# Four-layer transformer with mixed attention forms, memory keys and squared-ReLU MLPs

A Trainium2 kernel in raw Bass, and a series of changes to it. Each change is traced through the code, then its result is given.

The kernel runs a list of projection, attention, output and MLP stages, and the tensor, scalar and vector engines walk the list in the same order. Weights stream through a ring of eight tiles: the scalar engine writes the high part `w_hi`, GpSimd writes the remainder `w_lo`, and the tensor engine makes three passes over high and low parts. Outside attention, the eight PSUM tensors serve as two sets of four banks chosen by `group % 2`, so one group accumulates while the other set is read out. Semaphores carry the order: `s_used` returns ring slots, `s_free` counts bank reads, `s_hlo` counts finished low parts of activations, and `s_tra` and `s_trv` count copies of transposed heads. A last group that has heads is finished during the following stage as its `carry`.

## The inputs

The reference program's inputs, by name, type and shape:

~~~text
x: float32 [1, 512, 1024]
g_mix: float32 [2, 1024]
g_mlp: float32 [2, 1024]
w_in_even: float32 [1, 1024, 2304]
a_q_gain: float32 [1, 64]
a_k_gain: float32 [1, 64]
b_q_gain: float32 [1, 64]
b_k_gain: float32 [1, 64]
b_sinks: float32 [1, 8]
w_out_even: float32 [1, 1024, 1024]
w_in_odd: float32 [1, 1024, 3088]
b_forget: float32 [1, 16]
c_q_gain: float32 [1, 64]
c_k_gain: float32 [1, 64]
w_out_odd: float32 [1, 1024, 1024]
w_up: float32 [2, 1024, 4096]
w_down: float32 [2, 4096, 1024]
mem_2: float32 [1, 256, 1024]
norm_mix_2: float32 [2, 1024]
norm_mlp_2: float32 [2, 1024]
a_w_in_2: float32 [1, 1024, 2560]
a_conv_2: float32 [1, 3, 768]
b_w_q_2: float32 [1, 1024, 1024]
b_q_norm_2: float32 [1, 64]
b_lam_2: float32 [1, 4, 64]
b_subln_2: float32 [1, 128]
kv_norm_2: float32 [1024]
w_kv_2: float32 [1024, 1536]
k_norm_2: float32 [64]
mem_norm_2: float32 [1024]
w_mem_kv_2: float32 [2, 1024, 512]
mem_q_norm_2: float32 [2, 64]
mem_k_norm_2: float32 [2, 64]
w_o_2: float32 [2, 1024, 1024]
w_up_2: float32 [2, 1024, 4096]
w_down_2: float32 [2, 4096, 1024]
~~~

## The kernel

This version passes the check below. Parts that the changes do not touch are left out, as marked.

~~~python
import numpy as np
import concourse.bass as bass
from concourse import mybir
from contextlib import ExitStack
F32 = mybir.dt.float32
F32R = mybir.dt.float32r
BF16 = mybir.dt.bfloat16
ALU = mybir.AluOpType
ACT = mybir.ActivationFunctionType
AX = mybir.AxisListType
P = 128
D = 1024
SEQ = 512
MEM = 256
FF = 4096
KT = D // P
TB = SEQ // P
HD = 64
TILE = 512
EPS = 1e-6
SUBLN_EPS = 1e-5
BIG = 1e30
LAM_INIT = 0.8 - 0.6 * float(np.exp(-0.3 * 1))
RING = 8
PAIRS = 4
HALVES = 2
HID = FF // HALVES // P
C_IDENT, C_MEAN, C_DELTA, C_LOGW, C_WIN, C_TRI, C_CAUSAL, C_CHUNK, C_COS, C_SIN = (
    0, 128, 256, 768, 1280, 1536, 2048, 2176, 2304, 2336)
C_ALL = 2368
V_GAIN = {n: 8 * i for i, n in enumerate(
    ["mix0", "mix1", "mlp0", "mlp1", "mixb0", "mixb1", "mlpb0", "mlpb1", "kv", "mem"])}
V_CONV = 80
V_SUB = 98
V_HEAD = {n: 99 + HD * i for i, n in enumerate(
    ["aq", "ak", "bq", "bk", "cq", "ck", "dq", "dk", "mq0", "mq1", "mk0", "mk1"])}
V_SINK = 99 + 12 * HD
V_FORGET = V_SINK + 8
V_LAM = V_FORGET + 16
V_ALL = V_LAM + 256
DILATIONS = ((128, 1), (512, 4), (2048, 16))
# ... lines 42 to 63 left out
class Group:
    def __init__(self, form, width=TILE, heads=0, gains=(), rope=0, qk=(), scale=1.0, v=None, t=None):
        self.form = form
        self.width = width
        self.slots = 8 if width == TILE else 4
        self.heads = heads
        self.gains = gains
        self.rope = rope
        self.qk = qk
        self.scale = scale
        self.v = v
        self.t = t
class Stage:
    def __init__(self, kind, **kw):
        self.kind = kind
        self.norm = kw.get("norm")
        self.groups = kw.get("groups", [])
        self.mem = kw.get("mem", False)
        self.rbc = kw.get("rbc", False)
        self.forget = kw.get("forget", False)
        self.heads = kw.get("heads", [])
        self.diff = kw.get("diff", False)
        self.z = kw.get("z", 0)
        self.last = kw.get("last", False)
# ... lines 88 to 101 left out
MLP_TILES = 64
MLP_GROUPS = 6
TURN = dict(tile=MLP_TILES, group=MLP_GROUPS, free=24, stat=1, var=1, hid=HID, bc=1,
            rn=1)
def build(nc, w_all, w_f, x_t, mem_t, consts_d, vecs_d, out_t):
    ctx = ExitStack()
    with ctx:
        def sb(name, shape, dt=F32, where=ctx):
            return where.enter_context(nc.sbuf_tensor(name, shape, dt))
        def sem(name):
            return ctx.enter_context(nc.semaphore(name))
# ... lines 113 to 168 left out
        ps = [ctx.enter_context(nc.psum_tensor(f"ps{i}", [P, 512], F32)) for i in range(8)]
# ... lines 170 to 219 left out
        def tiles(tensor, first, n):
            return [tensor[:, first + j, :] for j in range(n)]
        def v_to(first):
            return lambda b, w: vN[:, b, first:first + w]
        ATT = -(HD ** -0.5)
        stages = []
        stages.append(Stage("proj", norm="mem", mem=True, groups=[
            Group("N", heads=4, gains=((0, 4, f"mk{l}"),), qk=[mem_kT[:, l, c, :] for c in range(2)],
                  v=(lambda l: lambda b, w: mem_v[:, l, b, :])(l)) for l in range(2)]))
        stages.append(Stage("proj", norm="mix0", groups=[
            Group("N", heads=8, gains=((0, 8, "aq"),), qk=tiles(qT, 0, 4), scale=ATT),
            Group("N", heads=8, gains=((0, 8, "ak"),), qk=tiles(kT, 0, 4)),
            Group("N", heads=8, gains=((0, 8, "bq"),), qk=tiles(qT, 4, 4), scale=ATT),
            Group("N", width=256, heads=2, gains=((0, 2, "bk"),), qk=tiles(kT, 4, 1), v=v_to(512)),
            Group("N", v=v_to(0))]))
        def rows(tensor, tile, base):
            return tensor[base:base + HD, tile, :]
# ... lines 237 to 239 left out
        def v_from(tensor, first, width=HD):
            return lambda j: tensor[:, j, first:first + width]
# ... lines 242 to 249 left out
        stages.append(Stage("mlp", norm="mlp0"))
        stages.append(Stage("proj", norm="mix1", forget=True, groups=[
            Group("N", heads=8, gains=((0, 8, "cq"),), qk=tiles(qT, 0, 4), scale=ATT),
            Group("N", heads=8, gains=((0, 8, "cq"),), qk=tiles(qT, 4, 4), scale=ATT),
            Group("N", heads=8, gains=((0, 8, "ck"),), qk=tiles(kT, 0, 4)),
            Group("N", heads=8, gains=((0, 8, "ck"),), qk=tiles(kT, 4, 4)),
            Group("N", v=v_to(0)), Group("N", v=v_to(512))]))
        stages.append(Stage("attn", heads=[
            Head([rows(qT, h // 2, HD * (h % 2))], [rows(kT, h // 2, HD * (h % 2))], causal,
                 v_from(vN, HD * h), h // 2, HD * (h % 2), mask=causal_b, forget=h) for h in range(16)]))
        stages.append(Stage("out"))
        stages.append(Stage("mlp", norm="mlp1"))
        def memory_heads(layer):
            return [Head([rows(qT, 6 + h // 2, HD * (h % 2))],
                         [mem_kT[HD * (h % 2):HD * (h % 2) + HD, layer, h // 2, :]], [(0, 2)] * TB,
                         (lambda l, h: lambda j: mem_v[:, l, j, HD * h:HD * h + HD])(layer, h),
                         6 + h // 2, HD * (h % 2)) for h in range(4)]
        c_t = [("c", j) for j in range(6)] + [("h", j) for j in range(6)] + [("b", j) for j in range(6)]
        stages.append(Stage("proj", norm="mixb0", rbc=True, groups=[
            Group("T", t=c_t[0:4]),
            Group("N", width=256, heads=4, gains=((0, 4, "mq0"),), qk=tiles(qT, 6, 2), scale=ATT),
            Group("T", t=c_t[4:8]), Group("T", t=c_t[8:12]),
            Group("T", t=c_t[12:16]), Group("T", width=256, t=c_t[16:18])]))
        stages.append(Stage("attn", heads=memory_heads(0), z=6))
        stages.append(Stage("out"))
        stages.append(Stage("mlp", norm="mlpb0"))
        stages.append(Stage("proj", norm="mixb1", groups=[
            Group("N", heads=8, gains=((0, 8, "dq"),), rope=8, qk=tiles(qT, 0, 4), scale=ATT),
            Group("N", heads=8, gains=((0, 4, "dq"), (4, 4, "mq1")), rope=4, qk=tiles(qT, 4, 4), scale=ATT)]))
        stages.append(Stage("proj", norm="kv", groups=[
            Group("N", heads=8, gains=((0, 8, "dk"),), rope=8, qk=tiles(kT, 0, 4)),
            Group("N", heads=4, gains=((0, 4, "dk"),), rope=4, qk=tiles(kT, 4, 2),
                  v=lambda b, w: vD[:, b, 0:w]),
            Group("N", v=lambda b, w: vD[:, b, 256:256 + w])]))
        stages.append(Stage("attn", diff=True, heads=[
            Head([rows(qT, 3 * n + h // 2, HD * (h % 2)) for n in range(2)],
                 [rows(kT, 3 * n + h // 2, HD * (h % 2)) for n in range(2)], causal,
                 v_from(vD, P * h, P), piece=h, mask=chunk_b) for h in range(6)] + memory_heads(1)))
        stages.append(Stage("out"))
        stages.append(Stage("mlp", norm="mlpb1", last=True))
        at = dict(tile=0, group=0, free=0, hin=0, sq=0, stat=0, var=0, bc=0, t=0, tra=0, trv=0, rn=0,
                  sm=0, unit=0, head=0, pt=0, pta=0, ptv=0, hid=0, tr=0)
        carry = None
        x_free = 0
        for n, s in enumerate(stages):
            s.prev, s.next = (stages[n - 1] if n else None), (stages[n + 1] if n + 1 < len(stages) else None)
            s.at = dict(at)
            s.carry = carry
            s.x_free = x_free
            s.h_free = 0 if n < 2 else at["tile"] - (32 if s.prev.kind == "mlp" else 0)
            if s.norm:
                at["hin"] += 8
                at["sq"] += 8
            if carry:
                carry.sq0 = at["sq"]
                at["sq"] += carry.blocks
                carry = None
            if s.kind == "proj":
                at["stat"] += 1
                at["rn"] += 1
                at["var"] += 1
                at["bc"] += s.rbc
                for g in s.groups:
                    g.blocks = (len(g.t) if g.form == "T" else 2 if s.mem else TB)
                    g.tile0, g.grp, g.free0, g.var, g.t0 = at["tile"], at["group"], at["free"], at["var"], at["t"]
                    g.tra0, g.trv0, g.sq0, g.tr0 = at["tra"], at["trv"], at["sq"], at["tr"]
                    g.end = g.tile0 + g.slots
                    at["tile"] += g.slots
                    at["group"] += 1
                    at["free"] += g.blocks
                    if g.heads:
                        if g is s.groups[-1]:
                            carry = g
                        else:
                            at["sq"] += g.blocks
                        at["var"] += 1
                        at["t"] += 1
                        at["tr"] += 1
                        at["tra"] += (len(g.qk) + 1) // 2
                        at["trv"] += len(g.qk) // 2
                assert not carry or stages[n + 1].kind == "proj"
            elif s.kind == "attn":
                for place, h in enumerate(s.heads):
                    h.sm0, h.unit0, h.idx, h.pt0 = at["sm"], at["unit"], at["head"], at["pt"]
                    h.copied = []
                    for j in range(len(h.queries)):
                        at["pt"] += 1
                        at["ptv" if j % 2 else "pta"] += 1
                        h.copied.append((s_ptv, at["ptv"]) if j % 2 else (s_pta, at["pta"]))
                    at["sm"] += TB * len(h.qs)
                    at["unit"] += TB
                    at["head"] += 1
                    if h.piece is None and h.base:
                        at["hin"] += 1
                        h.hin = at["hin"] + min(place + 2, s.z)
                at["hin"] += s.z
                if s.diff:
                    at["sq"] += 6
                    at["var"] += 1
            elif s.kind == "out":
                if s.prev.diff:
                    at["hin"] += 6
                    at["tr"] += 6
                at["tile"] += 16
                at["group"] += 2
                at["free"] += 8
            else:
                for k, d in TURN.items():
                    if k in at:
                        at[k] += HALVES * d
            if s.kind in ("out", "mlp"):
                x_free = at["free"]
        TOTAL = at["tile"]
        LOADED = TOTAL + 8
        assert LOADED == w_all.shape[0] * 2, (LOADED, w_all.shape)
        class Order:
            def __init__(self, eng, step):
                self.eng, self.step, self.n, self.last = eng, step, {}, None
            def do(self, ins, signal=None):
                self.last = signal or self.step
                ins.then_inc(self.last, 1)
                self.n[id(self.last)] = self.n.get(id(self.last), 0) + 1
            def sync(self):
                self.eng.wait_ge(self.last, self.n[id(self.last)])
# ... lines 374 to 394 left out
        def _(pool):
            def low(slot, ready):
                pool.wait_ge(s_whi, ready)
                nc.gpsimd.tensor_tensor(w_lo[:, slot], stage_w[:, slot // 2, slot % 2],
                                        w_hi[:, slot].bitcast(F32), ALU.subtract).then_inc(s_wlo, 1)
            whole = LOADED // RING
            with pool.Fori(0, whole) as c:
                for j in range(RING):
                    low(j, c * RING + (j + 1))
            for j in range(LOADED - whole * RING):
                low(j, whole * RING + j + 1)
        @block.tensor
        def _(pe):
            mm = nc.tensor.matmul
            passes = ((0, 0), (0, 1), (1, 0))
            def bank(group, b):
                return ps[4 * (group % 2) + b]
            def wait_weights(n, i=None, d=0):
                pe.wait_ge(s_wlo, n + 1 if i is None else i * d + (n + 1))
            def group_mm(s, g, k, slot, part, first, last):
                w = (w_hi, w_lo)
                h = (hid_hi, hid_lo) if s.mem else (h_hi, h_lo)
                ins = None
                for b in range(g.blocks):
                    out = bank(g.grp, b)
                    for n, (a, m) in enumerate(passes):
                        st, en = first and n == 0, last and n == 2
                        if g.form == "T":
                            ins = mm(out[:, :], w[a][:, slot, part * 256 + b * P:part * 256 + b * P + P],
                                     h[m][:, k, :], start=st, stop=en)
                        else:
                            ins = mm(out[:, 0:g.width], h[a][:, k, b * P:(b + 1) * P],
                                     w[m][:, slot, part * 256:part * 256 + g.width], start=st, stop=en)
                return ins
            def stat_mm(s, to):
                ins = None
                for b in range(2 if s.mem else TB):
                    ins = mm(to[:, b:b + 1], ssum[:, b * P:(b + 1) * P], mean_w[:, 0:1], start=True, stop=True)
                ins.then_inc(s_stat, 1)
            def bc_mm(to):
                for b in range(TB):
                    ins = mm(to[:, b * P:(b + 1) * P], mean_w, rms_bc[:, b * P:(b + 1) * P],
                             start=True, stop=True)
                ins.then_inc(s_bc, 1)
            def transposes(g):
                pe.wait_ge(s_t, g.t0 + 1)
                pe.wait_ge(s_free, g.free0 + g.blocks)
                for c in range(len(g.qk)):
                    for b in range(g.blocks):
                        ins = nc.tensor.transpose(bank(g.grp, c)[:, b * P:(b + 1) * P],
                                                  tn[:, g.grp % 2, b, c * P:(c + 1) * P], ident)
                ins.then_inc(s_tr, 1)
            def proj(s):
                A = s.at
                other = s.groups[0].grp + 1
                for gi, g in enumerate(s.groups):
                    prev = s.groups[gi - 1] if gi else s.carry
                    before = (s.groups[gi - 2] if gi > 1 else s.carry if gi else
                              s.prev.groups[-2] if s.carry else None)
                    need = g.free0 - (prev.blocks if prev else 4 if s.prev else 0)
                    if need:
                        pe.wait_ge(s_free, need)
                    if gi == 1:
                        pe.wait_ge(s_rn, A["rn"] + 1)
                        if s.rbc:
                            pe.wait_ge(s_rbc, A["bc"] + 1)
                        if s.forget:
                            pe.wait_ge(s_fabs, 1)
                    if before and before.heads:
                        pe.wait_ge(s_tra, before.tra0 + (len(before.qk) + 1) // 2)
                        if len(before.qk) > 1:
                            pe.wait_ge(s_trv, before.trv0 + len(before.qk) // 2)
                    parts = TILE // g.width
                    for j in range(g.slots):
                        wait_weights(g.tile0 + j)
                        for part in range(parts):
                            k = j * parts + part
                            if gi == 0:
                                pe.wait_ge(s_hlo, A["hin"] + k + 1)
                            ins = group_mm(s, g, k, (g.tile0 + j) % RING, part, k == 0, k == KT - 1)
                        ins.then_inc(s_used, 1)
                        if gi == 0 and j == g.slots * 3 // 4 - 1:
                            pe.wait_ge(s_sqc, A["sq"] + 8)
                            if s.prev:
                                pe.wait_ge(s_free, g.free0)
                            stat_mm(s, bank(other, 0))
                        if gi and prev.heads and j == g.slots * 3 // 4 - 1:
                            transposes(prev)
                        if s.forget and gi == 5 and j == 5:
                            pe.wait_ge(s_flog, 1)
                            pe.wait_ge(s_free, g.free0)
                            for b in range(TB):
                                cm = mm(bank(g.grp + 1, 0)[0:16, b * P:SEQ], fl[:, b * 16:(b + 1) * 16],
                                        cst[:, C_TRI:C_TRI + SEQ - b * P], start=b == 0, stop=b == TB - 1)
                            cm.then_inc(s_cmm, 1)
                    if gi == 0 and s.rbc:
                        pe.wait_ge(s_diag, A["bc"] + 1)
                        bc_mm(bank(other, 1))
                    if gi == 0 and s.forget:
                        pe.wait_ge(s_wf, 1)
                        for b in range(TB):
                            for k in range(KT):
                                for n, (a, m) in enumerate(passes):
                                    fm = mm(bank(other, 2)[:, b * 16:(b + 1) * 16],
                                            (h_hi, h_lo)[a][:, k, b * P:(b + 1) * P],
                                            (wf_hi, wf_lo)[m][:, k * 16:(k + 1) * 16],
                                            start=k == 0 and n == 0, stop=k == KT - 1 and n == 2)
                        fm.then_inc(s_fmm, 1)
                    if gi == 0 and s.carry:
                        pe.wait_ge(s_rn, A["rn"] + 1)
                        transposes(s.carry)
            def attention(s):
                A = s.at
# ... lines 508 to 512 left out
                def scores(h, i, m):
# ... lines 514 to 516 left out
                    if sm - 3 >= A["sm"]:
                        pe.wait_ge(s_prob, sm - 3 + 1)
                    plain = h.mask is None and h.forget is None
                    ins = mm(out[:, 0:n], h.qs[m][:, i * P:(i + 1) * P], h.ks[m][:, first:first + n],
                             start=True, stop=plain)
# ... lines 522 to 528 left out
                def turn(h, j):
                    if j == 0:
                        pe.wait_ge(s_pn, h.unit0 + TB)
                    if h.idx > A["head"]:
                        before = s.heads[h.idx - A["head"] - 1]
                        if j < len(before.queries):
                            pe.wait_ge(*before.copied[j])
                    for n, i in enumerate(h.queries[j]):
                        a = h.at_p[i] + (j - h.lo[i]) * P
                        ins = nc.tensor.transpose(ps[3 + j][:, n * P:(n + 1) * P], prob[:, h.idx % 2, a:a + P], ident)
                    ins.then_inc(s_pt, 1)
                def values(h, j):
                    pe.wait_ge(*h.copied[j])
                    if h.idx > A["head"] and j == 0:
                        before = s.heads[h.idx - A["head"] - 1]
                        if before.piece is not None:
                            pe.wait_ge(s_o, before.piece + 1)
                        elif before.base:
                            pe.wait_ge(s_hlo, before.hin)
                    q = h.queries[j]
                    t = probT[:, h.idx % 2, h.at_t[j]:h.at_t[j] + P * len(q)]
# ... lines 550 to 570 left out
                for n in range(len(s.heads) + 2):
# ... lines 572 to 578 left out
                    for what, count in ((("s", 3), ("v", 1), ("s", 1), ("v", 1), ("s", 1), ("v", 9), ("s", 1), ("t", 1),
                                         ("s", 1), ("t", 9), ("s", 9)) if many else
                                        (("s", 1), ("v", 1), ("s", 1), ("v", 1), ("s", 1), ("v", 9), ("t", 9), ("s", 9))):
                        for _ in range(count):
                            if what == "s" and score:
                                scores(new, *score.pop(0))
                            elif what == "v" and value:
                                values(old, value.pop(0))
                            elif what == "t" and turns:
                                turn(mid, turns.pop(0))
            def out_proj(s):
                A = s.at
                g0 = A["group"]
                pe.wait_ge(s_hlo, A["hin"])
                if s.prev.diff:
                    pe.wait_ge(s_y, 1)
                    for c in range(6):
                        if c >= 4:
                            pe.wait_ge(s_hlo, A["hin"] + c - 4 + 1)
                        for b in range(TB):
                            ins = nc.tensor.transpose(bank(g0 + 1, c % 4)[:, b * P:(b + 1) * P],
                                                      pieces[c // 2][:, b, (c % 2) * P:(c % 2) * P + P], ident)
                        ins.then_inc(s_tr, 1)
                for gi in range(2):
                    for j in range(KT):
                        n = A["tile"] + gi * 8 + j
                        wait_weights(n)
                        if s.prev.diff:
                            pe.wait_ge(s_hlo, A["hin"] + (min(j + 1, 6) if gi == 0 else 6))
                        for b in range(4):
                            for m, (a, c) in enumerate(passes):
                                ins = mm(bank(g0 + gi, b)[:, :], (w_hi, w_lo)[a][:, n % RING, b * P:(b + 1) * P],
                                         (h_hi, h_lo)[c][:, j, :], start=j == 0 and m == 0,
                                         stop=j == KT - 1 and m == 2)
                        ins.then_inc(s_used, 1)
            def mlp(s):
                A = s.at
                g0 = A["group"]
                with pe.Fori(0, HALVES) as i:
                    for gi in range(MLP_GROUPS):
                        up = gi < 4
                        base = 8 * gi if up else 32 + 16 * (gi - 4)
                        for j in range(8 if up else 16):
                            t = base + j
                            n = A["tile"] + t
                            pe.wait_ge(s_wlo, i * MLP_TILES + (n + 1))
                            if gi == 0:
                                pe.wait_ge(s_hlo, A["hin"] + j + 1)
                            if gi == 4:
                                pe.wait_ge(s_hid, i * HID + (A["hid"] + j + 1))
                            src = (h_hi, h_lo) if up else (hid_hi, hid_lo)
                            for b in range(4):
                                if j == 0:
                                    pe.wait_ge(s_free, i * 24 + (A["free"] + 4 * gi - 8 + b + 1))
                                    if gi == 1 and b == 0:
                                        pe.wait_ge(s_rbc, i * 1 + (A["bc"] + 1))
                                for m, (a, c) in enumerate(passes):
                                    ins = mm(bank(g0 + gi, b)[:, :], (w_hi, w_lo)[a][:, n % RING, b * P:(b + 1) * P],
                                             src[c][:, j, :], start=j == 0 and m == 0,
                                             stop=j == (7 if up else 15) and m == 2)
                            ins.then_inc(s_used, 1)
                            if gi == 0 and j == 5:
                                pe.wait_ge(s_sqc, A["sq"] + 8)
                                pe.wait_ge(s_free, i * 24 + A["free"])
                                stat_mm(s, bank(g0 + 1, 0))
                            if gi == 0 and j == 7:
                                pe.wait_ge(s_diag, i * 1 + (A["bc"] + 1))
                                bc_mm(bank(g0 + 1, 1))
            pe.wait_ge(s_in[0], 16)
            pe.wait_ge(s_set, 1)
            for s in stages:
                {"proj": proj, "attn": attention, "out": out_proj, "mlp": mlp}[s.kind](s)
        def source(s):
            return (kT, MEM) if s.mem else (xT, SEQ)
        def hi_lo(s):
            return (hid_hi, hid_lo) if s.mem else (h_hi, h_lo)
        @block.scalar
        def _(act):
# ... lines 657 to 661 left out
            split = [0]
            def split_to(limit):
                while split[0] < min(limit, LOADED):
                    n = split[0]
                    act.wait_ge(s_load[n // 2 % PAIRS], 16 * (n // RING + 1))
                    if n >= RING:
                        act.wait_ge(s_used, n - RING + 1)
                    do(nc.scalar.activation(w_hi[:, n % RING], stage_w[:, n // 2 % PAIRS, n % 2], ACT.Copy), s_whi)
                    split[0] += 1
            def square(q, src, scale=1.0):
                if q >= 2:
                    act.wait_ge(s_sqc, q - 1)
                do(nc.scalar.activation(sqb[:, q % 2, 0:src.shape[-1]], src, ACT.Square, scale=scale), s_sq)
            def norm_input(s, tiles):
                A = s.at
# ... lines 677 to 687 left out
            def take_root(v, w):
                act.wait_ge(s_var, v + 1)
                do(nc.scalar.activation(root[:, 0:w], var[:, 0:w], ACT.Sqrt), s_root)
            def head_squares(s, g):
                act.wait_ge(s_used, g.end)
                act.wait_ge(s_rn, s.at["rn"] + 1)
                for b in range(g.blocks):
                    square(g.sq0 + b, ps[4 * (g.grp % 2) + b][:, 0:HD * g.heads], rn[:, b:b + 1])
                take_root(g.var, g.heads * g.blocks)
            def transposed(g):
                for c in range(0, len(g.qk), 2):
                    act.wait_ge(s_tr, g.tr0 + 1)
                    do(nc.scalar.activation(g.qk[c], ps[4 * (g.grp % 2) + c][:, 0:P * g.blocks], ACT.Copy,
                                            scale=g.scale), s_tra)
            def proj(s):
                A = s.at
                split_to(A["tile"] + RING)
                if s.prev is None or s.prev.kind == "proj":
                    norm_input(s, range(KT))
                if s.carry:
                    head_squares(s.prev, s.carry)
                g0 = s.groups[0]
                split_to(g0.tile0 + g0.slots * 3 // 4 + RING)
                take_root(A["var"], 2 if s.mem else TB)
                if s.forget:
                    split_to(g0.end + RING)
                    act.wait_ge(s_fabs, 1)
                    do(nc.scalar.activation(fe[:], fa[:], ACT.Exp, scale=-1.0))
                    sync()
                    do(nc.scalar.activation(fl[:], fe[:], ACT.Ln, bias=1.0), s_fln)
                if s.carry:
                    split_to(g0.end + RING)
                    transposed(s.carry)
                for gi, g in enumerate(s.groups):
                    split_to(g.end + RING)
                    if not g.heads or (g is s.groups[-1]):
                        continue
                    head_squares(s, g)
                    nxt = s.groups[gi + 1]
                    split_to(nxt.tile0 + nxt.slots * 3 // 4 + RING)
                    transposed(g)
                if s.forget:
                    act.wait_ge(s_cmm, 1)
                    do(nc.scalar.activation(c_hi[:], ps[4 * ((s.groups[5].grp + 1) % 2)][0:16, :], ACT.Copy), s_chi)
            def attention(s):
                A = s.at
                split_to(A["tile"] + RING)
                def exps(h, i):
                    unit = h.unit0 + i
# ... lines 737 to 755 left out
                def copies(h):
                    if h.idx - 2 >= A["head"]:
                        act.wait_ge(s_pv, h.idx - 1)
                    for j in range(0, len(h.queries), 2):
                        act.wait_ge(s_pt, h.pt0 + j + 1)
                        w = P * len(h.queries[j])
                        do(nc.scalar.activation(probT[:, h.idx % 2, h.at_t[j]:h.at_t[j] + w], ps[3 + j][:, 0:w],
                                                ACT.Copy), s_pta)
                def output(h):
                    if h.piece is not None:
                        act.wait_ge(s_pv, h.idx + 1)
                        p = pieces[h.piece // 2][:, :, (h.piece % 2) * P:(h.piece % 2) * P + P]
                        do(nc.scalar.activation(p, ps[7][:, :].rearrange("p (b d) -> p b d", b=TB), ACT.Copy), s_o)
                    elif h.base:
                        act.wait_ge(s_pv, h.idx + 1)
                        do(nc.scalar.activation(h_hi[:, h.tile, :], ps[7][:, :], ACT.Copy), s_hhi)
# ... lines 772 to 790 left out
                    take_root(A["var"], 24)
            def out_proj(s):
                A = s.at
                split_to(A["tile"] + RING)
                if s.prev.diff:
                    for c in range(6):
                        act.wait_ge(s_tr, A["tr"] + c + 1)
                        do(nc.scalar.activation(h_hi[:, c, :], ps[4 * ((A["group"] + 1) % 2) + c % 4][:, :], ACT.Copy,
                                                scale=vec[:, V_SUB:V_SUB + 1]), s_hhi)
                split_to(A["tile"] + 16 + RING)
                norm_input(s.next, range(KT))
            def mlp(s):
                A = s.at
                for half in range(HALVES):
                    t0 = A["tile"] + half * MLP_TILES
                    split_to(t0 + 6 + RING)
                    take_root(A["var"] + half, TB)
                    for u in range(4):
                        split_to(t0 + 8 * (u + 1) + RING)
                        for b in range(4):
                            t = 4 * u + b
                            hid = A["hid"] + half * HID + t
                            act.wait_ge(s_free, A["free"] + 24 * half + t + 1)
                            if hid >= 2:
                                act.wait_ge(s_hid, hid - 1)
                            do(nc.scalar.activation(hsq[:, t % 2], relu[:, t % 2], ACT.Square), s_hsq)
                            sync()
                            do(nc.scalar.activation(hid_hi[:, t], hsq[:, t % 2], ACT.Copy), s_hidhi)
                    early = half == HALVES - 1 and not s.last
                    if early:
                        split_to(t0 + 48 + RING)
                        norm_input(s.next, range(4))
                    split_to(t0 + MLP_TILES + RING)
                    if early:
                        norm_input(s.next, range(4, KT))
# ... lines 826 to 835 left out
        def _(dve):
# ... lines 837 to 840 left out
            def norm_input(s, tiles):
                A = s.at
# ... lines 843 to 845 left out
                for j in tiles:
                    dve.wait_ge(s_hhi, A["hin"] + j + 1)
                    do(stt(lo[:, j, 0:m], x[:, j, 0:m], vec[:, g + j:g + j + 1], hi[:, j, 0:m].bitcast(F32),
                           ALU.mult, ALU.subtract), s_hlo)
# ... lines 850 to 856 left out
            def rsqrt(out, v, w, signal=None):
                dve.wait_ge(s_root, v + 1)
                do(nc.vector.reciprocal(inv[:, 0:w], root[:, 0:w]))
                sync()
                do(tt(newt[:, 0:w], inv[:, 0:w], inv[:, 0:w], ALU.mult))
                sync()
                do(tt(newt[:, 0:w], newt[:, 0:w], var[:, 0:w], ALU.mult))
                sync()
                do(vs(newt[:, 0:w], newt[:, 0:w], -0.5, 1.5, ALU.mult, ALU.add))
                sync()
                do(tt(out, inv[:, 0:w], newt[:, 0:w], ALU.mult), signal)
                sync()
            def token_norm(s, other, turn=0):
                A = s.at
# ... lines 871 to 881 left out
            def forget_gates(s):
                bank = ps[4 * ((s.groups[0].grp + 1) % 2) + 2]
                dve.wait_ge(s_fmm, 1)
                for b in range(TB):
                    do(stt(fz[:, 16 * b:16 * b + 16], bank[:, 16 * b:16 * b + 16], rn[:, b:b + 1],
                           vec[:, V_FORGET:V_FORGET + 16], ALU.mult, ALU.add))
                sync()
                do(stt(fa[:], fz[:], -1.0, fz[:], ALU.mult, ALU.max), s_fabs)
                dve.wait_ge(s_fln, 1)
                do(stt(fa[:], fz[:], 0.0, fl[:], ALU.min, ALU.subtract))
                sync()
                do(nc.vector.tensor_copy(fl[:], fa[:]), s_flog)
# ... lines 894 to 942 left out
            def values(g, b):
                q = g.heads * HD
                do(vs(g.v(b, g.width - q), ps[4 * (g.grp % 2) + b][:, q:g.width], rn[:, b:b + 1], None, ALU.mult),
                   s_free)
# ... lines 947 to 968 left out
            def transposed(g):
                for c in range(1, len(g.qk), 2):
                    dve.wait_ge(s_tr, g.tr0 + 1)
                    do(vs(g.qk[c], ps[4 * (g.grp % 2) + c][:, 0:P * g.blocks], g.scale, None, ALU.mult), s_trv)
            def proj(s):
                A = s.at
                if s.prev is None or s.prev.kind == "proj":
                    norm_input(s, range(KT))
                if s.carry:
                    dve.wait_ge(s_used, s.carry.end)
                    heads(s.prev, s.carry)
                token_norm(s, s.groups[0].grp + 1)
# ... lines 981 to 1003 left out
            def attention(s):
                A = s.at
# ... lines 1006 to 1052 left out
                def copies(h):
                    if len(h.queries) > 1 and h.idx - 2 >= A["head"]:
                        dve.wait_ge(s_pv, h.idx - 1)
                    for j in range(1, len(h.queries), 2):
                        dve.wait_ge(s_pt, h.pt0 + j + 1)
                        w = P * len(h.queries[j])
                        do(nc.vector.tensor_copy(probT[:, h.idx % 2, h.at_t[j]:h.at_t[j] + w], ps[3 + j][:, 0:w]), s_ptv)
                hin = [A["hin"]]
                def low_part(tile, src):
                    hin[0] += 1
                    dve.wait_ge(s_hhi, hin[0])
                    do(tt(h_lo[:, tile, :], src, h_hi[:, tile, :].bitcast(F32), ALU.subtract), s_hlo)
                for n in range(len(s.heads) + 2):
# ... lines 1066 to 1101 left out
            def residual(s, group, first):
                for b in range(4):
                    x = xT[:, first + b, :]
                    do(tt(x, x, ps[4 * (group % 2) + b][:, :], ALU.add), s_free)
                    yield b
            def out_proj(s):
                A = s.at
                if s.prev.diff:
                    for c in range(6):
                        dve.wait_ge(s_hhi, A["hin"] + c + 1)
                        do(stt(h_lo[:, c, :], ps[4 * ((A["group"] + 1) % 2) + c % 4][:, :], vec[:, V_SUB:V_SUB + 1],
                               h_hi[:, c, :].bitcast(F32), ALU.mult, ALU.subtract), s_hlo)
# ... lines 1114 to 1120 left out
            def mlp(s):
                A = s.at
                for half in range(HALVES):
                    t0 = A["tile"] + half * MLP_TILES
                    hid = A["hid"] + half * HID
                    token_norm(s, A["group"] + 1, half)
                    def low(t):
                        dve.wait_ge(s_hidhi, hid + t + 1)
                        do(tt(hid_lo[:, t], hsq[:, t % 2], hid_hi[:, t].bitcast(F32), ALU.subtract), s_hid)
                    for u in range(4):
                        dve.wait_ge(s_used, t0 + 8 * (u + 1))
                        for b in range(4):
                            t = 4 * u + b
                            if hid + t >= 2:
                                dve.wait_ge(s_hsq, hid + t - 1)
                            do(stt(relu[:, t % 2], ps[4 * ((A["group"] + u) % 2) + b][:, :], 0.0, rms_bc[:],
                                   ALU.max, ALU.mult), s_free)
                            if t:
                                low(t - 1)
                    low(HID - 1)
                    early = half == HALVES - 1 and not s.last
                    dve.wait_ge(s_used, t0 + 48)
                    for b in residual(s, A["group"], 0):
                        pass
                    if early:
                        norm_input(s.next, range(4))
                    dve.wait_ge(s_used, t0 + MLP_TILES)
                    for b in residual(s, A["group"] + 1, 4):
                        if early:
                            norm_input(s.next, [4 + b])
                    sync()
# ... lines 1152 to 1165 left out
            for s in stages:
# ... lines 1167 to 1170 left out
                if s is stages[0]:
# ... lines 1172 to 1174 left out
                    do(vs(lam[:, 4:5], lam[:, 5:6], -LAM_INIT, None, ALU.add))
def square_tiles(w, cols=None):
    out = []
    n = 0
    while n < w.shape[1]:
        width = TILE if (cols is None or cols[0] == TILE) else 256
        if cols is not None:
            cols = cols[1:]
        part = w[:, n:n + width]
        if width == TILE:
            out.append(part.reshape(-1, P, TILE))
        else:
            out.append(part.reshape(-1, 2, P, 256).transpose(0, 2, 1, 3).reshape(-1, P, TILE))
        n += width
    return out
def weight_stream(a):
    def mem_kv(l):
        return square_tiles(a["w_mem_kv_2"][l])
    def mlp(up, down):
        out = []
        for h in range(HALVES):
            w = FF // HALVES
            out += square_tiles(up[:, h * w:(h + 1) * w]) + square_tiles(down[h * w:(h + 1) * w])
        return out
    e = a["w_in_even"][0]
    aq, ak, av, bq, bk, bv = np.split(e, [512, 1024, 1536, 2048, 2176], axis=1)
    bq = bq.reshape(D, 2, 4, HD).transpose(0, 2, 1, 3).reshape(D, 512)
    o = a["w_in_odd"][0]
    b0 = a["a_w_in_2"][0]
    parts = mem_kv(0) + mem_kv(1)
    parts += square_tiles(np.concatenate([aq, ak, bq, bk, bv, av], 1), [TILE] * 3 + [256, TILE])
    parts += square_tiles(a["w_out_even"][0]) + mlp(a["w_up"][0], a["w_down"][0])
    parts += square_tiles(o[:, :3072]) + square_tiles(a["w_out_odd"][0]) + mlp(a["w_up"][1], a["w_down"][1])
    gate_b, gate_c, hv, qm = np.split(b0, [768, 1536, 2304], axis=1)
    parts += square_tiles(np.concatenate([gate_c[:, :TILE], qm, gate_c[:, TILE:], hv, gate_b], 1),
                          [TILE, 256] + [TILE] * 3 + [256])
    parts += square_tiles(a["w_o_2"][0]) + mlp(a["w_up_2"][0], a["w_down_2"][0])
    parts += square_tiles(a["b_w_q_2"][0]) + square_tiles(a["w_kv_2"])
    parts += square_tiles(a["w_o_2"][1]) + mlp(a["w_up_2"][1], a["w_down_2"][1])
    parts.append(parts[-1][:RING])
    w = np.concatenate(parts, 0)
    return np.ascontiguousarray(w.reshape(-1, 2, P, TILE).transpose(0, 2, 1, 3))
def kernel(**inputs):
    import concourse.bacc as _bacc
    from concourse import mybir as _mybir
    from concourse.bass_utils import run_bass_kernel_spmd as _run
    a = {k: np.asarray(v) for k, v in inputs.items()}
    def column(v):
        return v.reshape(-1, P).T
    def across(v):
        return np.broadcast_to(v.reshape(1, -1), (P, v.size))
# ... lines 1226 to 1233 left out
    arrays = {
# ... lines 1235 to 1239 left out
        "in_consts": constants(),
        "in_vecs": np.ascontiguousarray(np.concatenate(vecs, 1)),
    }
    nc = _bacc.Bacc("TRN2", target_bir_lowering=False, num_devices=1)
    args = [nc.dram_tensor(n, x.shape, _mybir.dt.from_np(x.dtype), kind="ExternalInput").ap()
            for n, x in arrays.items()]
    out = nc.dram_tensor("out_xT", (D, SEQ), _mybir.dt.float32, kind="ExternalOutput").ap()
# ... lines 1247 to 1251 left out
~~~

## The check

Each version is built for the chip and then run in the instruction-level simulator with its race detector on. The run must end, and the outputs must be finite and agree with the reference within bounds. A version can fail by a data race (a PSUM bank conflict among them), a semaphore race, a deadlock, NaN or inf, wrong values, a read of memory that it has not written, or a refusal by the build. The simulator fills memory that was never written with NaN and refuses most reads of bytes that still belong to an earlier tile.

## Change 1, to the kernel above

~~~diff
--- before.py
+++ after.py
@@ -266,9 +266,8 @@
                          6 + h // 2, HD * (h % 2)) for h in range(4)]
         c_t = [("c", j) for j in range(6)] + [("h", j) for j in range(6)] + [("b", j) for j in range(6)]
         stages.append(Stage("proj", norm="mixb0", rbc=True, groups=[
-            Group("T", t=c_t[0:4]),
             Group("N", width=256, heads=4, gains=((0, 4, "mq0"),), qk=tiles(qT, 6, 2), scale=ATT),
-            Group("T", t=c_t[4:8]), Group("T", t=c_t[8:12]),
+            Group("T", t=c_t[0:4]), Group("T", t=c_t[4:8]), Group("T", t=c_t[8:12]),
             Group("T", t=c_t[12:16]), Group("T", width=256, t=c_t[16:18])]))
         stages.append(Stage("attn", heads=memory_heads(0), z=6))
         stages.append(Stage("out"))
@@ -637,7 +636,7 @@
                                              src[c][:, j, :], start=j == 0 and m == 0,
                                              stop=j == (7 if up else 15) and m == 2)
                             ins.then_inc(s_used, 1)
-                            if gi == 0 and j == 5:
+                            if gi == 0 and j == 3:
                                 pe.wait_ge(s_sqc, A["sq"] + 8)
                                 pe.wait_ge(s_free, i * 24 + A["free"])
                                 stat_mm(s, bank(g0 + 1, 0))
@@ -707,7 +706,7 @@
                 if s.carry:
                     head_squares(s.prev, s.carry)
                 g0 = s.groups[0]
-                split_to(g0.tile0 + g0.slots * 3 // 4 + RING)
+                split_to(g0.tile0 + g0.slots // 2 + RING)
                 take_root(A["var"], 2 if s.mem else TB)
                 if s.forget:
                     split_to(g0.end + RING)
@@ -803,7 +802,7 @@
                 A = s.at
                 for half in range(HALVES):
                     t0 = A["tile"] + half * MLP_TILES
-                    split_to(t0 + 6 + RING)
+                    split_to(t0 + 4 + RING)
                     take_root(A["var"] + half, TB)
                     for u in range(4):
                         split_to(t0 + 8 * (u + 1) + RING)
@@ -1206,8 +1205,7 @@
     parts += square_tiles(a["w_out_even"][0]) + mlp(a["w_up"][0], a["w_down"][0])
     parts += square_tiles(o[:, :3072]) + square_tiles(a["w_out_odd"][0]) + mlp(a["w_up"][1], a["w_down"][1])
     gate_b, gate_c, hv, qm = np.split(b0, [768, 1536, 2304], axis=1)
-    parts += square_tiles(np.concatenate([gate_c[:, :TILE], qm, gate_c[:, TILE:], hv, gate_b], 1),
-                          [TILE, 256] + [TILE] * 3 + [256])
+    parts += square_tiles(qm, [256]) + square_tiles(np.concatenate([gate_c, hv, gate_b], 1), [TILE] * 4 + [256])
     parts += square_tiles(a["w_o_2"][0]) + mlp(a["w_up_2"][0], a["w_down_2"][0])
     parts += square_tiles(a["b_w_q_2"][0]) + square_tiles(a["w_kv_2"])
     parts += square_tiles(a["w_o_2"][1]) + mlp(a["w_up_2"][1], a["w_down_2"][1])
~~~

The change moves the `mq0` group to the front of `mixb0`, reorders its weights, issues the MLP `stat_mm` at `j == 3`, and shortens `split_to` ahead of `take_root`. Two things are to be checked: whether `weight_stream` packs the `mixb0` tiles in the order and widths its groups consume, and whether every `stat_mm` is reachable with the tiles split before `take_root` waits on `s_var`.

`square_tiles(qm, [256])` turns 1024 rows by 256 columns into 4 tiles of two 128-row blocks each. The concatenated `gate_c`, `hv` and `gate_b` are 2304 columns, cut as four 512s and one 256, giving 8, 8, 8, 8 and 4 tiles. The groups take 4 slots, then 8, 8, 8, 8 and 4, and `c_t` runs through c, h and b in 128-column steps. All 40 tiles match in order and width.

In a projection with 8 slots, `stat_mm` follows `j == 5` and needs tiles through `tile0 + 5`. `split_to(g0.tile0 + g0.slots // 2 + RING)` splits through `tile0 + 11`; its last wait is `s_used` at `tile0 + 4`, raised at `j == 3`. For `mq0` with 4 slots, `stat_mm` follows `j == 2`, the split ends at `tile0 + 9`, and its last wait is met at `j == 1`.

In the MLP, `split_to(t0 + 4 + RING)` ends on `s_used` at `t0 + 4`, which the tile at `j == 3` raises before `stat_mm`. None of these splits waits on tensor work placed after `stat_mm`, so `take_root` waits on reachable work.

Verdict: it passes the check.

Result: the version passed the check.

## Change 2, on top of change 1

~~~diff
--- before.py
+++ after.py
@@ -266,8 +266,9 @@
                          6 + h // 2, HD * (h % 2)) for h in range(4)]
         c_t = [("c", j) for j in range(6)] + [("h", j) for j in range(6)] + [("b", j) for j in range(6)]
         stages.append(Stage("proj", norm="mixb0", rbc=True, groups=[
+            Group("T", t=c_t[0:4]),
             Group("N", width=256, heads=4, gains=((0, 4, "mq0"),), qk=tiles(qT, 6, 2), scale=ATT),
-            Group("T", t=c_t[0:4]), Group("T", t=c_t[4:8]), Group("T", t=c_t[8:12]),
+            Group("T", t=c_t[4:8]), Group("T", t=c_t[8:12]),
             Group("T", t=c_t[12:16]), Group("T", width=256, t=c_t[16:18])]))
         stages.append(Stage("attn", heads=memory_heads(0), z=6))
         stages.append(Stage("out"))
@@ -450,7 +451,7 @@
                     prev = s.groups[gi - 1] if gi else s.carry
                     before = (s.groups[gi - 2] if gi > 1 else s.carry if gi else
                               s.prev.groups[-2] if s.carry else None)
-                    need = g.free0 - (prev.blocks if prev else 4 if s.prev else 0)
+                    need = g.free0 - (prev.blocks if prev else 0)
                     if need:
                         pe.wait_ge(s_free, need)
                     if gi == 1:
@@ -472,9 +473,9 @@
                                 pe.wait_ge(s_hlo, A["hin"] + k + 1)
                             ins = group_mm(s, g, k, (g.tile0 + j) % RING, part, k == 0, k == KT - 1)
                         ins.then_inc(s_used, 1)
-                        if gi == 0 and j == g.slots * 3 // 4 - 1:
+                        if gi == 0 and j == g.slots // 2 - 1:
                             pe.wait_ge(s_sqc, A["sq"] + 8)
-                            if s.prev:
+                            if s.carry:
                                 pe.wait_ge(s_free, g.free0)
                             stat_mm(s, bank(other, 0))
                         if gi and prev.heads and j == g.slots * 3 // 4 - 1:
~~~

The change lists a `T` group first in `mixb0` again, issues projection `stat_mm` at half of group 0, and alters the `s_free` waits before it. Two things are to be checked: whether each `mixb0` group reads the tiles that `weight_stream` packed for it, and whether `need` alone keeps `stat_mm` off an unread `bank(other, 0)` when `s.carry` is `None`.

`weight_stream` emits `square_tiles(qm, [256])` first, so `mixb0` receives 4 `qm` tiles and then 8 tiles of `gate_c` columns 0 to 511. The stage now lists `Group("T", t=c_t[0:4])` with 8 slots, then `mq0` with 4. At `j` 0 to 3 the `T` group reads `qm` tiles, each two 128-row blocks of 256 columns, as 512 columns of rows `k`. At `j` 4 to 7 it multiplies `gate_c` row blocks 0 to 3 by activation blocks 4 to 7. `mq0` then reads `gate_c` row blocks 4 to 7 as pairs of half-width blocks. Both orders use 12 slots, so the `LOADED` assertion holds, every wait is met, and later groups are aligned.

With `s.carry` `None`, `prev` is `None` at `gi == 0` and `need` equals `g.free0`. That wait covers every counted bank read of earlier stages, so `bank(other, 0)` is safe.

The tiles c0 to c3 and the memory queries are therefore products with the wrong weights. They feed the following attention and output stages, and the output is wrong.

Verdict: it gives wrong values.

Result: the version gave wrong values.

~~~text
output 0 (1, 512, 1024): relative error 1.153e+00 (under 2e-2 is asked for); farthest at (0, 241, 92): -2144.343505859375 for 2397.324462890625
~~~

## Change 3, on top of change 1

~~~diff
--- before.py
+++ after.py
@@ -448,9 +448,8 @@
                 other = s.groups[0].grp + 1
                 for gi, g in enumerate(s.groups):
                     prev = s.groups[gi - 1] if gi else s.carry
-                    before = (s.groups[gi - 2] if gi > 1 else s.carry if gi else
-                              s.prev.groups[-2] if s.carry else None)
-                    need = g.free0 - (prev.blocks if prev else 4 if s.prev else 0)
+                    before = s.groups[gi - 2] if gi > 1 else s.carry if gi else None
+                    need = g.free0 - (prev.blocks if prev else 0)
                     if need:
                         pe.wait_ge(s_free, need)
                     if gi == 1:
@@ -472,9 +471,9 @@
                                 pe.wait_ge(s_hlo, A["hin"] + k + 1)
                             ins = group_mm(s, g, k, (g.tile0 + j) % RING, part, k == 0, k == KT - 1)
                         ins.then_inc(s_used, 1)
-                        if gi == 0 and j == g.slots * 3 // 4 - 1:
+                        if gi == 0 and j == g.slots // 2 - 1:
                             pe.wait_ge(s_sqc, A["sq"] + 8)
-                            if s.prev:
+                            if s.carry:
                                 pe.wait_ge(s_free, g.free0)
                             stat_mm(s, bank(other, 0))
                         if gi and prev.heads and j == g.slots * 3 // 4 - 1:
~~~

The change issues projection `stat_mm` at half of group 0, alters its `s_free` waits, and drops the wait on `s.prev.groups[-2]` before a carried stage's first group. Two things are to be checked: whether the remaining waits order that group's matmuls after the `transposed` reads of its banks, and whether `need` protects `bank(other, 0)` when `s.carry` is `None`.

A carried stage's group 0 has `grp` two above `s.prev.groups[-2]`, so both use the same four banks. Its first matmul still waits for `s_hlo` at `A["hin"] + k + 1`, an increment from that stage's own `norm_input`, where the vector engine in turn waits for `s_hhi`. The scalar `proj` issues `transposed(g)` inside the group loop of `s.prev`, ahead of the next call's `norm_input(s, range(KT))`. Only `g is s.groups[-1]` becomes `carry`, so the odd copies of `groups[-2]` belong to the previous stage on the vector engine too, whose next `proj` opens with `norm_input`. The Trainium skill (PSUM — Partial Sum Buffer) states that both queues are strict FIFO, so `s_hlo` rises behind both sets of copies.

With `s.carry` `None`, `need` is `g.free0`. In stage 0 that is zero and no bank was used. After an MLP it includes all 2 × 24 reads, ending with `residual(s, A["group"] + 1, 4)`. Twelve groups keep the parity, so those last four reads are of the banks of `other`. `stat_mm` therefore overwrites a bank already read.

Verdict: it passes the check.

Result: the version passed the check.

## Change 4, on top of change 3

~~~diff
--- before.py
+++ after.py
@@ -340,7 +340,7 @@
                     at["head"] += 1
                     if h.piece is None and h.base:
                         at["hin"] += 1
-                        h.hin = at["hin"] + min(place + 2, s.z)
+                        h.hin = at["hin"]
                 at["hin"] += s.z
                 if s.diff:
                     at["sq"] += 6
@@ -448,7 +448,8 @@
                 other = s.groups[0].grp + 1
                 for gi, g in enumerate(s.groups):
                     prev = s.groups[gi - 1] if gi else s.carry
-                    before = s.groups[gi - 2] if gi > 1 else s.carry if gi else None
+                    before = (s.groups[gi - 2] if gi > 1 else s.carry if gi else
+                              s.prev.groups[-2] if s.carry else None)
                     need = g.free0 - (prev.blocks if prev else 0)
                     if need:
                         pe.wait_ge(s_free, need)
~~~

The change removes the `min(place + 2, s.z)` term from `h.hin` and restores the wait on `s.prev.groups[-2]` before a carried stage's first group. Two things are to be checked: whether `s_hlo` at `before.hin` implies that `ps[7]` has been read before `values` overwrites it, and whether the restored `s_tra` and `s_trv` targets are reached without later tensor-engine work.

In the stage with `z=6`, call `A["hin"]` H. The bookkeeping counts eight `s_hlo` increments: one for each of two heads with base 64, and six from `at["hin"] += s.z`. `low_part` raises them one call at a time. The removed term counted the `z` tiles ahead of a head: head 1 has `place` 1, so `min(1 + 2, 6)` is 3 and its own low part is increment H + 4. Now `h.hin` is H + 1, which the first `z` tile reaches.

Heads 0 and 1 fill the two halves of `ps[7]`, and head 1's low part reads all 128 partitions. For head 2 at `j == 0`, `values` waits for `s_pta`, a scalar count, and for `before.hin`. Neither orders its matmul into partitions 0 to 63 after that vector read. The Trainium skill (PSUM — Partial Sum Buffer) says hardware does not arbitrate such accesses, so this is a race.

The restored wait is no obstacle: `transposes(prev)` for `groups[-2]` stands at `j == 5` of the previous stage's last group, earlier in the tensor stream.

Verdict: it fails with a data race.

Result: the version failed with a data race.

~~~text
PsumBankConflict: PSUM bank conflict (core 0): PE WRITE(ps7) and the earlier DVE READ(ps7) both use PSUM bank 7, partitions 0-31, and nothing orders them: the earlier instruction is DVE instruction #1276 and engine PE is only synchronized with DVE instructions through #1273. Two engines may not access one 2048-byte PSUM bank within the same 32-partition quadrant at the same time, reads included and whether or not their bytes overlap (here partitions 0-127 on DVE and 0-63 on PE): the bank is one single-ported RAM per partition and the hardware does not arbitrate. On trn2 the NEFF runs to completion and NRT reports TRAINIUM_NC_ERROR_TYPE_PSUM_COLLISION (NRT_EXEC_COMPLETED_WITH_ERR, code 1004), a colliding read can return corrupted data and a colliding Activation or DVE write is mostly dropped; measured for every pairing of a PE write, an Activation read or write and a DVE read or write in one block, clean across quadrants and across banks. Order the two with a semaphore wait, or put them on different banks. (neuron-cc's scheduler fences such pairs, in a pass concourse does not run; Tile serializes the accesses to each PSUM bank.)
[cut]
~~~

## Change 5, on top of change 3

~~~diff
--- before.py
+++ after.py
@@ -448,7 +448,8 @@
                 other = s.groups[0].grp + 1
                 for gi, g in enumerate(s.groups):
                     prev = s.groups[gi - 1] if gi else s.carry
-                    before = s.groups[gi - 2] if gi > 1 else s.carry if gi else None
+                    before = (s.groups[gi - 2] if gi > 1 else s.carry if gi else
+                              s.prev.groups[-2] if s.carry else None)
                     need = g.free0 - (prev.blocks if prev else 0)
                     if need:
                         pe.wait_ge(s_free, need)
~~~

The change makes the first group of a stage with `s.carry` wait again on the transposed copies of `s.prev.groups[-2]`. Two things are to be checked: whether the `s_tra` and `s_trv` targets cover every `transposed` read of the banks that group overwrites, and whether the scalar and vector engines can reach those copies without tensor-engine work placed after the wait.

`bank` selects by `group % 2`, and a carried stage's group 0 has `grp` two above `s.prev.groups[-2]`, so it overwrites that group's four banks. `transposed` reads them at even `c` on the scalar engine, raising `s_tra`, and at odd `c` on the vector engine, raising `s_trv`. After the memory projection `len(before.qk)` is 2, so the targets are `tra0 + 1` and `trv0 + 1`. For the `kv` stage it is 4, so they are `tra0 + 2` and `trv0 + 2`. Each target equals the copies issued, so every read is covered.

`transposes(prev)` for `groups[-2]` is issued at `j == 5` of the previous stage's last group, ahead of the wait, and raises `s_tr`. On the scalar engine, `split_to(nxt.tile0 + nxt.slots * 3 // 4 + RING)` before `transposed(g)` ends on `s_used` at `nxt.tile0 + 6`, raised at that same `j`. The vector copy waits for `s_tr` at `g.tr0 + 1`. Only `g is s.groups[-1]` is handed on as `carry`, so `groups[-2]` is served in its own stage. Both targets are met by tensor work issued before the wait.

Verdict: it passes the check.

Result: the version passed the check.
